# A change to a kernel

A Trainium2 kernel in Tile. Each change is traced through the code before it is run; then its result is given, and at the end why.

## The inputs

From the reference program:

~~~python
D_MODEL = 1024
BATCH = 1
SEQ = 256
DEPTH = 2
CHUNK = 64
Q_BLOCK = 128
MLA_HEADS = 8
Q_LORA = 384
KV_LORA = 256
QK_NOPE = 64
QK_ROPE = 32
V_HEAD = 64
ROPE_THETA = 10000.0
MLSTM_HEADS = 8
MLSTM_HEAD_DIM = 64
MLSTM_W = MLSTM_HEADS * MLSTM_HEAD_DIM
MLSTM_CONV = 4
D_FF = 2816
FFN_CONV = 3
MLA_W = MLA_HEADS * V_HEAD
IN_SIZES = (Q_LORA, KV_LORA, QK_ROPE,
            MLSTM_W, MLSTM_W, MLSTM_W, MLSTM_W,
            MLSTM_HEADS, MLSTM_HEADS,
            D_MODEL, D_MODEL)
IN_COLS = sum(IN_SIZES)
kernel_name = "hybrid_mla_mlstm_convffn_adaln"
_drawn_inputs = setup_inputs
def setup_inputs(seed: int = 0) -> dict:
    key = jax.random.key(seed)
    ks = jax.random.split(key, 32)
    f32 = jnp.float32
    def nrm(k, shape, scale):
        return jax.random.normal(k, shape, f32) * scale
    def gain(k, shape):
        return 1.0 + 0.02 * jax.random.normal(k, shape, f32)
    offsets = jax.random.randint(ks[2], (BATCH, 1), 0, 4096, dtype=jnp.int32)
    positions = offsets + jnp.arange(SEQ, dtype=jnp.int32)[None, :]
    gate_b = jnp.concatenate([
        0.1 * jax.random.normal(ks[12], (DEPTH, MLSTM_HEADS), f32),
        3.0 + 3.0 * jax.random.uniform(ks[13], (DEPTH, MLSTM_HEADS), f32)], axis=-1)
    return {
        "x": nrm(ks[0], (BATCH, SEQ, D_MODEL), 1.0),
        "c": nrm(ks[1], (BATCH, D_MODEL), 1.0),
        "positions": positions,
        "ada_w": nrm(ks[3], (DEPTH, D_MODEL, 6 * D_MODEL), 0.5 * D_MODEL ** -0.5),
        "ada_b": nrm(ks[4], (DEPTH, 6 * D_MODEL), 0.02),
        "norm_mix_w": gain(ks[5], (DEPTH, D_MODEL)),
        "w_in": nrm(ks[6], (DEPTH, D_MODEL, IN_COLS), D_MODEL ** -0.5),
        "q_norm_w": gain(ks[7], (DEPTH, Q_LORA)),
        "kv_norm_w": gain(ks[8], (DEPTH, KV_LORA)),
        "w_uq": nrm(ks[9], (DEPTH, Q_LORA, MLA_HEADS * (QK_NOPE + QK_ROPE)), Q_LORA ** -0.5),
        "w_ukv": nrm(ks[10], (DEPTH, KV_LORA, MLA_HEADS * (QK_NOPE + V_HEAD)), KV_LORA ** -0.5),
        "mlstm_conv_w": nrm(ks[11], (DEPTH, MLSTM_CONV, 2 * MLSTM_W), MLSTM_CONV ** -0.5),
        "mlstm_conv_b": nrm(ks[14], (DEPTH, 2 * MLSTM_W), 0.02),
        "mlstm_gate_b": gate_b,
        "mlstm_head_norm_w": gain(ks[15], (DEPTH, MLSTM_W)),
        "w_br_mla": nrm(ks[16], (DEPTH, MLA_W, D_MODEL), MLA_W ** -0.5),
        "w_br_mlstm": nrm(ks[17], (DEPTH, MLSTM_W, D_MODEL), MLSTM_W ** -0.5),
        "w_out": nrm(ks[18], (DEPTH, D_MODEL, D_MODEL), D_MODEL ** -0.5),
        "norm_ffn_w": gain(ks[19], (DEPTH, D_MODEL)),
        "ffn_w_up": nrm(ks[20], (DEPTH, D_MODEL, 2 * D_FF), D_MODEL ** -0.5),
        "ffn_conv_w": nrm(ks[21], (DEPTH, FFN_CONV, 2 * D_FF), FFN_CONV ** -0.5),
        "ffn_conv_b": nrm(ks[22], (DEPTH, 2 * D_FF), 0.02),
        "ffn_w_down": nrm(ks[23], (DEPTH, D_FF, D_MODEL), D_FF ** -0.5),
        "final_norm_w": gain(ks[24], (D_MODEL,)),
    }
def setup_inputs(seed=0):
    import zlib
    import numpy as np
    out = dict(_drawn_inputs(seed))
    spreads = {}
    factors = {'norm_mix_w': 8.0,
     'q_norm_w': 8.0,
     'kv_norm_w': 8.0,
     'mlstm_conv_b': 64.0,
     'mlstm_head_norm_w': 8.0,
     'norm_ffn_w': 6.136,
     'ffn_conv_b': 6.438,
     'final_norm_w': 8.469}
    for name, (base, spread) in spreads.items():
        noise = np.random.default_rng([zlib.crc32(name.encode()), seed]).standard_normal(out[name].shape)
        drawn = base * np.exp(spread * noise) if base else spread * noise
        out[name] = __import__('jax').numpy.asarray(drawn.astype(out[name].dtype))
    for name, factor in factors.items():
        out[name] = (out[name] * factor).astype(out[name].dtype)
    return out
~~~

## The kernel

This version passes the check below. Parts that the changes do not touch are left out, as marked.

~~~python
import math
from contextlib import ExitStack
import numpy as np
import concourse.bacc as bacc
import concourse.bass as bass
import concourse.tile as tile
from concourse import mybir
from concourse.bass_utils import run_bass_kernel_spmd
F32 = mybir.dt.float32
F32R = mybir.dt.float32r
BF16 = mybir.dt.bfloat16
I32 = mybir.dt.int32
# ... lines 13 to 16 left out
P = 128
T = 256
D = 1024
KB = D // P
DEPTH = 2
NH = 8
# ... lines 23 to 26 left out
_OFF = {}
# ... lines 28 to 30 left out
    _OFF[_k] = _n
    _n += _w
NPP = _n
# ... lines 34 to 40 left out
C_MID = math.fmod(2.0 ** 4 / TWO_PI, 1.0)
D1 = _top_bits(C_MID, 11)
# ... lines 43 to 48 stand in the diff
        self.list, self.raws, self.parts = [], {}, {}
        self.loaded = self.at = 0
# ... lines 51 to 92 stand in the diff
        return self.parts.pop(n)
def hybrid_trunk(ctx, tc, a):
    nc = tc.nc
    pe, act, dve = nc.tensor, nc.scalar, nc.vector
    def pool(name, bufs, space=None):
        if space is None:
# ... lines 99 to 108 stand in the diff
    def nm(s):
        uid[0] += 1
        return f"{s}_{uid[0]}"
    def bank(tag, bufs):
        return psum.tile([P, 512], F32, name=nm(tag), tag=tag, bufs=bufs)
    def mm_bank():
        return bank("mm", 2)
    def aux_bank():
        return bank("aux", 3)
    def num_bank():
        return bank("num", 2)
    def y_bank():
        return bank("yb", 1)
    def w256(dt=F32, tag="w256", bufs=9):
        return work.tile([P, T], dt, name=nm(tag), tag=tag, bufs=bufs)
    def w384(tag="w384", bufs=6):
        return work.tile([P, 384], F32, name=nm(tag), tag=tag, bufs=bufs)
    def w512(tag="w512", bufs=4):
# ... lines 127 to 139 stand in the diff
                next(g)
            except StopIteration:
                sides.remove(g)
    def drain():
        while sides:
            advance()
    def unit(slots, evict=None, ada=()):
        for i, s in enumerate(slots):
            advance()
            W.emit_piece()
            if i in ada:
                pump()
            s()
        if evict is not None:
            spawn(evict)
    def fm_steps(out, w, h, ks, msl, h0=0, start=True, stop=True):
        wh, wl = w
        hh, hl = h
# ... lines 158 to 166 stand in the diff
        tsl = slice(tb * P, tb * P + P)
# ... lines 168 to 189 stand in the diff
                         start=k0 == 0, stop=k0 == 4)
            return run
        return [slot(j, k0) for j in range(2) for k0 in (0, 4)], outs
    mod = [const.tile([P, 48], F32, name=f"mod{l}") for l in range(DEPTH)]
    pp = const.tile([P, DEPTH, NPP], F32, name="pp")
    x = const.tile([P, KB, T], F32, name="x")
    sact = const.tile([P, D], F32, name="sact")
# ... lines 197 to 263 stand in the diff
            q = wt()
            dve.tensor_scalar(q[r_], pr[r_], M0, -M0, ALU.add, ALU.add)
            if first:
                dve.tensor_tensor(f[r_], pr[r_], q[r_], ALU.subtract)
# ... lines 268 to 278 stand in the diff
        dve.scalar_tensor_tensor(f[r_], f[r_], TWO_PI, low[r_], ALU.mult, ALU.add)
        k = wt()
        dve.tensor_scalar(k[r_], f[r_], 1.0 / TWO_PI, M0, ALU.mult, ALU.add)
        dve.tensor_scalar(k[r_], k[r_], -M0, None, ALU.add)
        dve.scalar_tensor_tensor(f[r_], k[r_], -PI_A, f[r_], ALU.mult, ALU.add)
# ... lines 284 to 292 left out
    def rsqrt_cols(v, n):
# ... lines 294 to 297 left out
        scale = 1.0
        for _ in range(3):
            t = small(n)
            y2 = small(n)
            if n <= 2:
                for j in range(n):
                    dve.tensor_scalar(t[:, j:j + 1], y[:, j:j + 1], y[:, j:j + 1], v[:, j:j + 1],
                                      ALU.mult, ALU.mult)
# ... lines 306 to 371 stand in the diff
        AA = mt([P, 2, 16], "AA")
        ealo = mt([P, 2, 8], "ealo")
# ... lines 374 to 396 stand in the diff
                sq = w256()
                act.activation(sq, src, AF.Square)
                dve.tensor_copy(cc_[:, i0 + i, :], src)
                sqs.append(sq)
# ... lines 401 to 407 left out
        def misc_evict(misc):
            act.activation(gt, misc[0:40], AF.Identity, bias=ppc(l, "gb", 0, 0, 40))
            r1 = w256()
            r2 = w256()
            dve.tensor_tensor(r1[64:96], misc[64:96], trig[64:96], ALU.mult)
            dve.tensor_tensor(r2[64:96], misc[96:128], trig[96:128], ALU.mult)
            kr = w256(tag="kr", bufs=1)
            dve.tensor_tensor(kr[64:96], r1[64:96], r2[64:96], ALU.add)
            for p0 in (64, 96):
                nc.gpsimd.dma_start(kall[p0:p0 + 32], kr[64:96].unsqueeze(1).to_broadcast([32, NH, T]))
            o_ = _OFF["hn"]
            dve.tensor_scalar(hnh, pp[:, l, o_:o_ + 4], 0.5, None, ALU.mult)
            yield
        def c_norms():
            v = small(4)
            for c, o, n in ((0, 0, 3), (2, 6, 2)):
# ... lines 424 to 444 stand in the diff
                pe.transpose(b1[:, tb * 40:tb * 40 + 40], gt[:, tb * P:(tb + 1) * P], ident[:40, :40])
# ... lines 446 to 448 left out
            def g8():
                return work.tile([P, 2, 8], F32, name=nm("g8"), tag="g8", bufs=10)
# ... lines 451 to 471 left out
            mg = 1.5 * 2.0 ** 15
# ... lines 473 to 479 stand in the diff
            pe.matmul(cs[:, 16:32], tri, LF[:, 1, :], start=False, stop=True)
            yield
            dve.tensor_copy(CS, cs[:, 0:32].rearrange("p (b g) -> p b g", b=2))
# ... lines 483 to 488 stand in the diff
                pe.transpose(at[0:8, tb * P:(tb + 1) * P], AA[:, tb, 0:8], ident)
            yield
# ... lines 491 to 496 stand in the diff
            for tb in range(2):
                pe.transpose(mt_[:, tb * 8:tb * 8 + 8], M[:, tb * P:(tb + 1) * P], ident[:8, :8])
# ... lines 499 to 503 left out
        def conv_silu(blk0, srcs):
# ... lines 505 to 619 left out
        def mlstm_out(i, nb):
# ... lines 621 to 628 left out
            den = small(8)
# ... lines 630 to 632 left out
            dve.reciprocal(den, den)
            ss = small(8)
            dve.tensor_reduce(ss, sqn, AX.X, ALU.add)
            v = small(8)
# ... lines 637 to 648 stand in the diff
                    pe.transpose(tr[:, b * T + tb * P:b * T + tb * P + P],
                                 hm[:, 4 * tb + 2 * b:4 * tb + 2 * b + 2, :], ident)
            yield
            yy = w512()[:, 0:512]
            dve.scalar_tensor_tensor(v2(yy), tho[:, 2 * i:2 * i + 2, :], 1.0, v2(tr), ALU.add, ALU.mult)
            yield
            for b in range(2):
                blk = 2 * i + b
                act.activation(ylh[:, blk, :], yy[:, b * T:(b + 1) * T], AF.Copy, scale=hnh[:, blk:blk + 1])
            yield
            for b in range(2):
# ... lines 660 to 704 stand in the diff
        def vm_slots(w, b):
            def slot(tb, k0):
                def run():
                    tm_steps(b[:, tb * T:(tb + 1) * T], w, h, range(k0, k0 + 4), tb, slice(0, 256),
                             start=k0 == 0, stop=k0 == 4)
                return run
            return [slot(tb, k0) for tb in range(2) for k0 in (0, 4)]
        def run_filler(i, ada=()):
            w = W.take()
            b = mm_bank()
            if i < 2:
                unit(vm_slots(w, b), vm_evict(i, b), ada)
                return
            def slot(j, k0):
                def run():
                    fm_steps(b[:, j * T:(j + 1) * T], w, h, range(k0, k0 + 4), slice(j * P, (j + 1) * P),
                             start=k0 == 0, stop=k0 == 4)
                return run
            unit([slot(j, k0) for j in range(2) for k0 in (0, 4)], gate_evict(i - 2, b), ada)
        run_filler(0, ada=(0, 2))
        yb = nb = None
        for hd in range(NH):
            if hd % 4 == 0:
# ... lines 728 to 735 stand in the diff
        ml = hpool.tile([P, KB, T], F32R, name=nm("ml"), tag="hl")
        def merge_a(m0, b):
            dst = tga[:, m0:m0 + 2, :]
# ... lines 739 to 747 left out
        for y, merge in (((yah, yal), merge_a), ((ylh, yll), merge_b)):
            for c in range(2):
                w = W.take()
                for q in range(2):
                    b = mm_bank()
                    def slot(j, b=b, w=w, q=q, y=y):
                        def run():
                            fm_steps(b[:, j * T:(j + 1) * T], w, y, range(4),
# ... lines 756 to 773 stand in the diff
            zs = []
            for s, src in enumerate(srcs):
                b = 2 * j + s
                z = w256(tag="z", bufs=4)
                act.activation(z, src, AF.Identity, bias=ppc(l, "fcb", b), scale=ppc(l, "fcw", 3 * b + 2))
# ... lines 779 to 789 left out
            t = w256()
            dve.tensor_tensor(t, g, zs[1], ALU.mult)
# ... lines 792 to 802 stand in the diff
            if s == 0:
                banks[m] = mm_bank()[:, :T]
            def slot(ks, out=banks[m], w=w, s=s):
                def run():
                    fm_steps(out, w, (gh, gl), ks, slice(0, P), h0=hb * s,
# ... lines 808 to 817 stand in the diff
            p, q = 2 * mp, 2 * mp + 1
            order += [(p, 0), (q, 0), (p, 1), (q, 1)] if mp < 3 else [(p, 0), (p, 1), (q, 0), (q, 1)]
        return order
    for l in range(DEPTH):
        for ci in range(7):
# ... lines 823 to 826 left out
        for ci in range(7, 19):
            W.add(a["w_in"][l, ci], KB, 256)
        for k in ("w_bra", "w_brl"):
            for c in range(2):
                W.add(a[k][l, c], 4, 512)
        for c in range(4):
            W.add(a["w_out"][l, c], KB, 256)
        for j in range(FB):
# ... lines 835 to 883 stand in the diff
    return np.moveaxis(v.reshape(v.shape[:-1] + (nb, P)), -1, -2)
def _pack(w, cols):
    K, M = w.shape
    w = w.reshape(K // P, P, M // cols, cols).transpose(2, 1, 0, 3)
    return np.ascontiguousarray(w.reshape(M // cols, P, (K // P) * cols))
# ... lines 889 to 894 left out
    cst = np.zeros((P, 2 * P), np.float32)
# ... lines 896 to 900 left out
    csts = np.zeros((P, 2), np.float32)
    csts[:, 0] = (10000.0 ** (-np.arange(16) / 16.0)).astype(np.float32)[i % 16]
    csts[:, 1] = np.where(i % 32 < 16, -1.0, 1.0)
    sel = np.zeros((40, NH), np.float32)
    for h in range(NH):
        sel[h, h] = 1.0
        sel[32 + h, h] = 1.0
    mrow = np.zeros((1, 2 * P), np.float32)
# ... lines 909 to 913 left out
    cq, ckv, kr, q, k, v, o, im, fm, ga, gl = [np.arange(off[j], off[j + 1]) for j in range(11)]
# ... lines 915 to 918 left out
    cols = []
# ... lines 920 to 928 left out
def _layout(i):
# ... lines 930 to 935 left out
    pp = np.zeros((P, DEPTH, NPP), np.float32)
# ... lines 937 to 940 left out
    for l in range(DEPTH):
# ... lines 942 to 955 left out
        put("fin", l, _blocks(i["final_norm_w"], 8))
# ... lines 957 to 964 stand in the diff
    out["w_ukv"] = per_layer(lambda l: _pack(i["w_ukv"][l][:, ukv_cols], 1024)[0])
    out["w_bra"] = per_layer(lambda l: _pack(i["w_br_mla"][l], 512))
    out["w_brl"] = per_layer(lambda l: _pack(i["w_br_mlstm"][l], 512))
    out["w_out"] = per_layer(lambda l: _pack(i["w_out"][l], 256))
# ... lines 969 to 985 left out
~~~

## The check

Each version is built for the chip and then run in the instruction-level simulator with its race detector on. The run must end, and the outputs must be finite and agree with the reference within bounds. A version can fail by a data race, a semaphore race, a deadlock, NaN or inf, wrong values, a read of memory that it has not written, or a refusal by the build. The simulator fills memory that was never written with NaN and refuses most reads of bytes that still belong to an earlier tile. Tile gives a tile its slot at its first write; tiles of one tag take their slots in the order in which the code first writes them, while other ready work may be reordered; a deadlock over slots is found when the kernel is built. The race detector takes semaphore waits and drains, with what follows from them, as order. Queue order serves between TensorE's matmuls and transposes, except in the row-tile case below; on another engine it does not order a compute instruction's write after an earlier compute instruction's read, whatever the distance. It also counts as data races, when nothing orders them, two engines on one PSUM bank and 32-partition quadrant, reads included; two matmuls from different row tiles of one tiling mode into one bank and quadrant; and two Pool instructions in which different Q7 cores both read or both write the same 16 partitions, the cores being counted from each operand's start partition. A wait on an engine's compute instruction covers its earlier compute instructions. Most reads of SBUF or PSUM bytes last written under another tensor's name are refused, padding included.

## Change 1, to the kernel above

~~~diff
--- before.py
+++ after.py
@@ -43,6 +43,16 @@
 D2 = C_MID - D1
 PI_A = 6.28125
 PI_B = TWO_PI - PI_A
+RSQ_SCALE = -2.0 * (-2.0 * (-2.0) ** 3) ** 3
+class _Part:
+    def __init__(self, nk, m):
+        self.nk, self.m, self.cut, self.tiles = nk, m, (nk + 1) // 2, []
+    def cols(self, i):
+        return (self.cut if i == 0 else self.nk - self.cut) * self.m
+    def at(self, k, sl):
+        i = int(k >= self.cut)
+        o = (k - i * self.cut) * self.m
+        return self.tiles[i][:, o + sl.start:o + sl.stop]
 class _Weights:
     def __init__(self, nc, raw, hi, lo, nm, ahead):
         self.nc, self.raw, self.hi, self.lo, self.nm, self.ahead = nc, raw, hi, lo, nm, ahead
@@ -51,42 +61,59 @@
         self.pieces = []
     def add(self, src, nk, m):
         self.list.append((src, nk, m))
-    def raw_tile(self, src, cols):
-        t = self.raw.tile([P, 2048], F32, name=self.nm("raw"), tag="raw")
-        self.nc.sync.dma_start(t[:, :cols], src)
-        return t
     def load_to(self, n):
         while self.loaded < min(n, len(self.list)):
             src, nk, m = self.list[self.loaded]
-            self.raws[self.loaded] = self.raw_tile(src, nk * m)
+            part = _Part(nk, m)
+            c0 = 0
+            for i in range(2):
+                c = part.cols(i)
+                t = self.raw.tile([P, 1024], F32, name=self.nm("raw"), tag="raw")
+                self.nc.sync.dma_start(t[:, :c], src[:, c0:c0 + c])
+                part.tiles.append(t)
+                c0 += c
+            self.raws[self.loaded] = part
             self.loaded += 1
-    def queue_split(self, n):
+    def queue_split(self, n, spare=None):
         if n >= len(self.list) or n in self.parts:
             return
         self.load_to(n + 1)
         src, nk, m = self.list[n]
         raw = self.raws.pop(n)
-        hi = self.hi.tile([P, 2048], F32R, name=self.nm("whi"), tag="whi")
-        lo = self.lo.tile([P, 2048], F32R, name=self.nm("wlo"), tag="wlo")
-        cols = nk * m
-        cut = (nk + 1) // 2 * m
-        def piece(c0, c1):
+        hi, lo = _Part(nk, m), _Part(nk, m)
+        def piece(i):
             def emit():
-                self.nc.scalar.copy(hi[:, c0:c1], raw[:, c0:c1])
-                self.nc.vector.tensor_tensor(lo[:, c0:c1], raw[:, c0:c1], hi[:, c0:c1].bitcast(F32),
-                                             ALU.subtract)
+                c = raw.cols(i)
+                r = raw.tiles[i][:, :c]
+                if spare:
+                    h = spare.tile([P, 1024], F32R, name=self.nm("shi"))
+                    l = spare.tile([P, 1024], F32R, name=self.nm("slo"))
+                else:
+                    h = self.hi.tile([P, 1024], F32R, name=self.nm("whi"), tag="whi")
+                    l = self.lo.tile([P, 1024], F32R, name=self.nm("wlo"), tag="wlo")
+                self.nc.scalar.copy(h[:, :c], r)
+                self.nc.vector.tensor_tensor(l[:, :c], r, h[:, :c].bitcast(F32), ALU.subtract)
+                hi.tiles.append(h)
+                lo.tiles.append(l)
             return emit
-        self.pieces += [piece(0, cut), piece(cut, cols)]
-        self.parts[n] = (hi[:, :cols].rearrange("p (k m) -> p k m", k=nk),
-                         lo[:, :cols].rearrange("p (k m) -> p k m", k=nk))
+        self.pieces += [piece(0), piece(1)]
+        self.parts[n] = (hi, lo)
     def emit_piece(self):
         if self.pieces:
             self.pieces.pop(0)()
+    def flush(self):
+        while self.pieces:
+            self.emit_piece()
+    def take_now(self, spare):
+        n = self.at
+        self.queue_split(n, spare)
+        self.flush()
+        self.at += 1
+        return self.parts.pop(n)
     def take(self):
         n = self.at
         self.queue_split(n)
-        while self.pieces:
-            self.emit_piece()
+        self.flush()
         self.at += 1
         self.load_to(n + 1 + self.ahead)
         self.queue_split(n + 1)
@@ -99,10 +126,12 @@
             return ctx.enter_context(tc.tile_pool(name=name, bufs=bufs))
         return ctx.enter_context(tc.tile_pool(name=name, bufs=bufs, space=space))
     const = pool("const", 1)
-    wraw = pool("wraw", 3)
-    whi = pool("whi", 3)
-    wlo = pool("wlo", 2)
+    wraw = pool("wraw", 5)
+    wada = pool("wada", 2)
+    whi = pool("whi", 5)
+    wlo = pool("wlo", 4)
     hpool = pool("hpool", 1)
+    upool = pool("upool", 1)
     work = pool("work", 1)
     psum = pool("psum", 1, PSUM)
     uid = [0]
@@ -127,13 +156,19 @@
         return work.tile([P, 520], F32, name=nm(tag), tag=tag, bufs=bufs)
     def small(n, dt=F32, bufs=16):
         return work.tile([P, n], dt, name=nm("sm"), tag=f"sm{n}", bufs=bufs)
+    def u_tile(tag):
+        return upool.tile([P, KB, T + 2], F32R, name=nm(tag), tag=tag)
     def v2(t):
         return t.rearrange("p (n t) -> p n t", n=2)
     W = _Weights(nc, wraw, whi, wlo, nm, ahead=2)
     sides = []
-    background = []
+    background, later, done = [], [], set()
     def spawn(g):
         sides.append(g)
+    def delayed(n, g):
+        for _ in range(n):
+            yield
+        yield from g
     def advance():
         for g in list(sides):
             try:
@@ -158,9 +193,9 @@
         for i, k in enumerate(ks):
             first = start and i == 0
             last = stop and i == len(ks) - 1
-            pe.matmul(out, wh[:, k, msl], hh[:, h0 + k, :], start=first, stop=False)
-            pe.matmul(out, wh[:, k, msl], hl[:, h0 + k, :], start=False, stop=False)
-            pe.matmul(out, wl[:, k, msl], hh[:, h0 + k, :], start=False, stop=last)
+            pe.matmul(out, wh.at(k, msl), hh[:, h0 + k, :], start=first, stop=False)
+            pe.matmul(out, wh.at(k, msl), hl[:, h0 + k, :], start=False, stop=False)
+            pe.matmul(out, wl.at(k, msl), hh[:, h0 + k, :], start=False, stop=last)
     def tm_steps(out, w, h, ks, tb, csl, start=True, stop=True):
         wh, wl = w
         hh, hl = h
@@ -168,22 +203,24 @@
         for i, k in enumerate(ks):
             first = start and i == 0
             last = stop and i == len(ks) - 1
-            pe.matmul(out, hh[:, k, tsl], wh[:, k, csl], start=first, stop=False)
-            pe.matmul(out, hl[:, k, tsl], wh[:, k, csl], start=False, stop=False)
-            pe.matmul(out, hh[:, k, tsl], wl[:, k, csl], start=False, stop=last)
-    def pair_slots(w, h, first=False):
-        if first:
-            outs = [mm_bank()[:, :T], mm_bank()[:, :T]]
-            def slot(ks, start, stop):
+            pe.matmul(out, hh[:, k, tsl], wh.at(k, csl), start=first, stop=False)
+            pe.matmul(out, hl[:, k, tsl], wh.at(k, csl), start=False, stop=False)
+            pe.matmul(out, hh[:, k, tsl], wl.at(k, csl), start=False, stop=last)
+    def pair_slots(w, h, outs=None, split=False):
+        if outs:
+            def slot(ks):
                 def run():
                     for k in ks:
                         for j in range(2):
                             fm_steps(outs[j], w, h, [k], slice(j * P, (j + 1) * P),
                                      start=k == 0, stop=k == KB - 1)
                 return run
-            return [slot(range(2 * i, 2 * i + 2), 0, 0) for i in range(4)], outs
-        b = mm_bank()
-        outs = [b[:, :T], b[:, T:2 * T]]
+            return [slot(range(2 * i, 2 * i + 2)) for i in range(4)], outs
+        if split:
+            outs = [mm_bank()[:, :T], mm_bank()[:, :T]]
+        else:
+            b = mm_bank()
+            outs = [b[:, :T], b[:, T:2 * T]]
         def slot(j, k0):
             def run():
                 fm_steps(outs[j], w, h, range(k0, k0 + 4), slice(j * P, (j + 1) * P),
@@ -197,67 +234,63 @@
     def ppc(l, key, i, p0=0, p1=P):
         o = _OFF[key] + i
         return pp[p0:p1, l, o:o + 1]
-    half_open = []
+    def ada_block(l, ci, tiles):
+        raw = tiles.tile([P, D], F32, name=nm("ada"), tag="ada")
+        nc.sync.dma_start(raw, a["ada"][l, ci])
+        dve.scalar_tensor_tensor(raw, raw, 0.5, sact, ALU.mult, ALU.mult, accum_out=mod[l][:, ci:ci + 1])
     def pump():
-        if half_open:
-            raw, l, ci = half_open.pop()
-            b = 1
-        elif background:
-            l, ci = background.pop(0)
-            raw = W.raw_tile(a["ada"][l, ci], 2048)
-            b = 0
-            half_open.append((raw, l, ci))
-        else:
+        if not background:
             return
-        v = raw[:, b * D:(b + 1) * D]
-        dve.scalar_tensor_tensor(v, v, 0.5, sact, ALU.mult, ALU.mult,
-                                 accum_out=mod[l][:, 2 * ci + b:2 * ci + b + 1])
-        if b and ci % 4 == 3:
-            s = ci // 4
+        l, ci = background.pop(0)
+        ada_block(l, ci, wada)
+        if ci % 8 == 7:
+            s = ci // 8
             cols = mod[l][:, 8 * s:8 * s + 8]
             o = _OFF["adab"] + 8 * s
             dve.tensor_tensor(cols, cols, pp[:, l, o:o + 8], ALU.add)
+            done.add((l, s))
             if s == 2:
                 dve.tensor_scalar(cols, cols, 0.5, None, ALU.mult)
     setup_stack = ExitStack()
     setup = setup_stack.enter_context(tc.tile_pool(name="setup", bufs=1))
-    posi = setup.tile([P, T], I32, name="posi")
-    nc.sync.dma_start(posi[64:128, :], a["pos"])
-    csts = setup.tile([P, 2], F32, name="csts")
-    nc.sync.dma_start(csts, a["csts"])
+    trig = const.tile([P, T], F32, name="trig")
+    trigq = const.tile([P, T], F32, name="trigq")
+    csts = const.tile([P, 2], F32, name="csts")
     crep = setup.tile([P, D], F32, name="crep")
     nc.sync.dma_start(crep, a["c"])
     nc.sync.dma_start(x, a["x"])
+    nc.scalar.dma_start(trigq[64:128, :].bitcast(I32), a["pos"])
+    nc.scalar.dma_start(csts, a["csts"])
     cst = const.tile([P, 2 * P], F32, name="cst")
-    nc.scalar.dma_start(cst, a["cst"])
-    nc.scalar.dma_start(pp, a["pp"])
+    nc.sync.dma_start(cst, a["cst"])
+    nc.sync.dma_start(pp, a["pp"])
     ident = cst[:, 0:P]
     tri = cst[:, P:2 * P]
+    identq = const.tile([P, P], F32, name="identq")
+    dve.tensor_scalar(identq, ident, 1.0 / RSQ_SCALE, None, ALU.mult)
     ones = const.tile([P, P], F32, name="ones")
     dve.memset(ones, 1.0)
     halfpi = const.tile([P, 1], F32, name="halfpi")
     dve.memset(halfpi, math.pi / 2)
     act.activation(sact, crep, AF.Tanh, scale=0.5)
     dve.scalar_tensor_tensor(sact, sact, 1.0, crep, ALU.add, ALU.mult)
-    trig = const.tile([P, T], F32, name="trig")
-    trigq = const.tile([P, T], F32, name="trigq")
     qscale = 96.0 ** -0.5
     def rotary_tables():
         r_ = slice(64, 128)
         M0 = 1.5 * 2.0 ** 23
         def wt():
-            return setup.tile([P, T], F32, name=nm("ang"), tag="ang", bufs=6)
+            return w256()
         ang = wt()
-        dve.tensor_scalar(ang[r_], posi[r_], csts[64:128, 0:1], None, ALU.mult)
+        dve.tensor_scalar(ang[r_], trigq[r_].bitcast(I32), csts[64:128, 0:1], None, ALU.mult)
         big = wt()
         dve.tensor_scalar(big[r_], ang[r_], M0 * 2.0 ** 16, -M0 * 2.0 ** 16, ALU.add, ALU.add)
         rem = wt()
         dve.tensor_tensor(rem[r_], ang[r_], big[r_], ALU.subtract)
         mid = wt()
         dve.tensor_scalar(mid[r_], rem[r_], M0 * 2.0 ** 4, -M0 * 2.0 ** 4, ALU.add, ALU.add)
-        low = setup.tile([P, T], F32, name="ang_low")
+        low = wt()
         dve.tensor_tensor(low[r_], rem[r_], mid[r_], ALU.subtract)
-        f = setup.tile([P, T], F32, name="ang_f")
+        f = wt()
         def turns(src, c, first):
             pr = wt()
             dve.tensor_scalar(pr[r_], src[r_], c, None, ALU.mult)
@@ -268,11 +301,14 @@
             else:
                 dve.tensor_tensor(pr[r_], pr[r_], q[r_], ALU.subtract)
                 dve.tensor_tensor(f[r_], f[r_], pr[r_], ALU.add)
+        yield
         turns(big, C1 * 2.0 ** -16, True)
+        yield
         turns(big, C2 * 2.0 ** -16, False)
         dve.scalar_tensor_tensor(f[r_], big[r_], C3 * 2.0 ** -16, f[r_], ALU.mult, ALU.add)
         turns(mid, D1 * 2.0 ** -4, False)
         dve.scalar_tensor_tensor(f[r_], mid[r_], D2 * 2.0 ** -4, f[r_], ALU.mult, ALU.add)
+        yield
         q = wt()
         dve.tensor_scalar(q[r_], f[r_], M0, -M0, ALU.add, ALU.add)
         dve.tensor_tensor(f[r_], f[r_], q[r_], ALU.subtract)
@@ -306,66 +342,116 @@
             else:
                 dve.tensor_tensor(t, y, y, ALU.mult)
                 dve.tensor_tensor(t, t, v, ALU.mult)
-            dve.scalar_tensor_tensor(y2, t, -3.0 * scale * scale, y, ALU.add, ALU.mult)
+            last = dve.scalar_tensor_tensor(y2, t, -3.0 * scale * scale, y, ALU.add, ALU.mult)
             scale = -2.0 * scale ** 3
             y = y2
-        return y, 1.0 / scale
-    def bcast_diag(y, n):
-        y, f = y
-        dg = w512()
+        assert scale == RSQ_SCALE
+        return y, last.ins
+    def bcast_mm(y, n):
+        bc = aux_bank()
         for j in range(n):
-            dve.tensor_scalar(dg[:, j * P:(j + 1) * P], ident, y[:, j:j + 1], f, ALU.mult, ALU.mult)
-        return dg
-    def bcast_mm(dg, n):
-        bc = aux_bank()
-        pe.matmul(bc[:, :n * P], ones, dg[:, :n * P], start=True, stop=True)
+            pe.matmul(bc[:, j * P:(j + 1) * P], y[:, j:j + 1].to_broadcast([P, P]), identq,
+                      start=True, stop=True)
         return bc
     def stat_mm(stat, k, sq):
         for tb in range(2):
             c = tb * KB + k
             pe.matmul(stat[:, c:c + 1], sq[:, tb * P:(tb + 1) * P], ones[:, 0:1], start=True, stop=True)
-    def x_rstd(stat):
+    class _Norm:
+        pass
+    def norm_start(l=None, wkey=None, sh=None, sc=None):
+        n = _Norm()
+        n.l, n.sh, n.stat, n.left = l, sh, num_bank(), KB
+        n.rs = n.h = n.u = None
+        if l is not None:
+            assert done >= {(l, sh), (l, sc)}
+            o = _OFF[wkey]
+            n.am = const.tile([P, 8], F32, name=nm("am"), tag="am", bufs=2)
+            dve.scalar_tensor_tensor(n.am, mod[l][:, 8 * sc:8 * sc + 8], 1.0, pp[:, l, o:o + 8],
+                                     ALU.add, ALU.mult)
+            uh, ul = n.u = u_tile("ua"), u_tile("ub")
+            shs = mod[l][:, 8 * sh:8 * sh + 8].unsqueeze(2).to_broadcast([P, KB, 2])
+            act.copy(uh[:, :, T:T + 2], shs)
+            dve.tensor_tensor(ul[:, :, T:T + 2], shs, uh[:, :, T:T + 2].bitcast(F32), ALU.subtract)
+        return n
+    def x_evict(b, src, gate, n):
+        dve.scalar_tensor_tensor(x[:, b, :], src, gate, x[:, b, :], ALU.mult, ALU.add)
+        yield
+        if n.u:
+            uh, ul = n.u
+            am = n.am[:, b:b + 1]
+            act.activation(uh[:, b, :T], x[:, b, :], AF.Copy, scale=am)
+        sq = w256()
+        act.activation(sq, x[:, b, :], AF.Square)
+        yield
+        if n.u:
+            dve.scalar_tensor_tensor(ul[:, b, :T], x[:, b, :], am, uh[:, b, :T].bitcast(F32),
+                                     ALU.mult, ALU.subtract)
+        stat_mm(n.stat, b, sq)
+        n.left -= 1
+    def rs_cols(stat):
         v = small(2)
         dve.tensor_reduce(v, stat[:, :2 * KB].rearrange("p (b k) -> p b k", b=2), AX.X, ALU.add)
         dve.tensor_scalar(v, v, 1.0 / D, EPS, ALU.mult, ALU.add)
-        return bcast_mm(bcast_diag(rsqrt_cols(v, 2), 2), 2)
-    def x_evict(b, src, gate, stat):
-        dve.scalar_tensor_tensor(x[:, b, :], src, gate, x[:, b, :], ALU.mult, ALU.add)
+        return rsqrt_cols(v, 2)[0]
+    def rs_tile(y):
+        bc = bcast_mm(y, 2)
+        rs = work.tile([P, T], F32, name=nm("rs"), tag="rs", bufs=1)
+        act.copy(rs, bc[:, :T])
+        return rs
+    def norm_rest(n):
+        while n.left:
+            yield
+        y = rs_cols(n.stat)
+        for _ in range(3):
+            yield
+        n.rs = rs_tile(y)
+        if n.l is None:
+            return
         yield
-        sq = w256()
-        act.activation(sq, x[:, b, :], AF.Square)
-        yield
-        stat_mm(stat, b, sq)
-    def split_h(t, hh, hl):
-        act.copy(hh, t)
-        dve.tensor_tensor(hl, t, hh.bitcast(F32), ALU.subtract)
-    def x_norm(l, wkey, sh, sc, rs):
-        o = _OFF[wkey]
-        am = small(8)
-        dve.scalar_tensor_tensor(am, mod[l][:, 8 * sc:8 * sc + 8], 1.0, pp[:, l, o:o + 8],
-                                 ALU.add, ALU.mult)
         hh = hpool.tile([P, KB, T], F32R, name=nm("hh"), tag="hh")
         hl = hpool.tile([P, KB, T], F32R, name=nm("hl"), tag="hl")
         ts = {}
         for k in range(KB + 1):
             if k < KB:
                 ts[k] = w256()
-                bias = mod[l][:, 8 * sh + k:8 * sh + k + 1]
-                dve.scalar_tensor_tensor(ts[k], x[:, k, :], am[:, k:k + 1], rs[:, :T], ALU.mult, ALU.mult)
+                bias = mod[n.l][:, 8 * n.sh + k:8 * n.sh + k + 1]
+                dve.scalar_tensor_tensor(ts[k], x[:, k, :], n.am[:, k:k + 1], n.rs, ALU.mult, ALU.mult)
                 act.activation(hh[:, k, :], ts[k], AF.Identity, bias=bias)
             if k:
-                bias = mod[l][:, 8 * sh + k - 1:8 * sh + k]
+                bias = mod[n.l][:, 8 * n.sh + k - 1:8 * n.sh + k]
                 dve.scalar_tensor_tensor(hl[:, k - 1, :], ts[k - 1], bias, hh[:, k - 1, :].bitcast(F32),
                                          ALU.add, ALU.subtract)
-        return hh, hl
-    def mixer(l, mx, rs):
+            if k % 3 == 2:
+                yield
+        n.h = hh, hl
+    def norm_h(n):
+        while n.h is None:
+            advance()
+        return n.h
+    def u_banks(i):
+        outs = (mm_bank(), mm_bank()) if i == 0 else (num_bank(), y_bank())
+        return [b[:, :T + 2] for b in outs]
+    def u_evict(n, outs, then):
+        while n.rs is None:
+            yield
+        ts = []
+        for o in outs:
+            shc = small(1)
+            act.copy(shc, o[:, T:T + 1])
+            t = w256()
+            dve.tensor_tensor(t, o[:, :T], n.rs, ALU.mult)
+            ts.append((t, shc))
+        for t, shc in ts:
+            dve.tensor_scalar(t, t, shc, None, ALU.add)
+        yield from then([t for t, _ in ts])
+    def mixer(l, n, begun):
         def sub(name):
             st = ExitStack()
             return st, st.enter_context(tc.tile_pool(name=f"{name}{l}", bufs=1, reuse_waits="tile"))
         def mt(shape, name, dt=F32):
             return mx.tile(shape, dt, name=nm(name), tag=name)
-        h = x_norm(l, "nm", 0, 1, rs)
-        gt = mt([40, T], "gt")
+        mx_stack, mx = sub("mx")
         II = mt([P, 2, 16], "II")
         LF = mt([P, 2, 16], "LF")
         CS = mt([P, 2, 16], "CS")
@@ -374,23 +460,20 @@
         floor = mt([P, 2, 8], "floor")
         vaug = mt([P, 2, NH, 65], "vaug")
         gs = mt([P, 2, 40], "gs")
-        ats = mt([8, T], "ats")
-        M = mt([8, T], "M")
         hnh = mt([P, 4], "hnh")
         qm = mt([P, 4, T], "qm")
         km = mt([P, 4, T], "km")
         tho = mt([P, 4, T], "tho")
-        tga = mt([P, 8, T], "tga")
-        yah = mt([P, 4, T], "yah", F32R)
-        yal = mt([P, 4, T], "yal", F32R)
         kall = mt([P, NH, T], "kall")
         qall = mt([P, NH, T], "qall")
         vv = mt([P, 2, 512], "vv")
         stA, sA = sub("cqkv")
-        ch = sA.tile([P, 5, T], F32R, name=nm("ch"), tag="ch")
-        cl = sA.tile([P, 5, T], F32R, name=nm("cl"), tag="cl")
+        gt = sA.tile([40, T], F32, name=nm("gt"), tag="gt")
+        ats = sA.tile([8, T], F32, name=nm("ats"), tag="ats")
+        M = sA.tile([8, T], F32, name=nm("M"), tag="M")
         cc_ = sA.tile([P, 5, T], F32, name=nm("cqkv"), tag="cqkv")
-        cbank = num_bank()
+        cbank = bank("aux", 3)
+        ch, cl = [], []
         def c_evict(i0, srcs):
             sqs = []
             for i, src in enumerate(srcs):
@@ -424,21 +507,24 @@
                 dve.tensor_reduce(v[:, c:c + 2], cbank[:, o:o + 2 * n].rearrange("p (b k) -> p b k", b=2),
                                   AX.X, ALU.add)
                 dve.tensor_scalar(v[:, c:c + 2], v[:, c:c + 2], 1.0 / (n * P), EPS, ALU.mult, ALU.add)
-            dg = bcast_diag(rsqrt_cols(v, 4), 4)
-            yield
-            bc = bcast_mm(dg, 4)
-            yield
+            y, _ = rsqrt_cols(v, 4)
+            yield
+            yield
+            bc = bcast_mm(y, 4)
+            yield
+            ch.append(u_tile("ua")[:, 0:5, :T])
+            cl.append(u_tile("ub")[:, 0:5, :T])
             ts = []
             for i in range(5):
                 t = w256()
                 wcol = ppc(l, "qn", i) if i < 3 else ppc(l, "kvn", i - 3)
                 bsl = bc[:, 0:T] if i < 3 else bc[:, T:2 * T]
                 dve.scalar_tensor_tensor(t, cc_[:, i, :], wcol, bsl, ALU.mult, ALU.mult)
-                act.copy(ch[:, i, :], t)
+                act.copy(ch[0][:, i, :], t)
                 ts.append(t)
             yield
             for i in range(5):
-                dve.tensor_tensor(cl[:, i, :], ts[i], ch[:, i, :].bitcast(F32), ALU.subtract)
+                dve.tensor_tensor(cl[0][:, i, :], ts[i], ch[0][:, i, :].bitcast(F32), ALU.subtract)
         def gates():
             b1 = aux_bank()
             for tb in range(2):
@@ -473,7 +559,8 @@
             for src, dst in ((lf, LF), (iT, II)):
                 dve.tensor_scalar(dst[:, :, 0:8], src, mg, -mg, ALU.add, ALU.add)
                 dve.tensor_tensor(dst[:, :, 8:16], src, dst[:, :, 0:8], ALU.subtract)
-            yield
+            for _ in range(6):
+                yield
             cs = aux_bank()
             pe.matmul(cs[:, 0:16], tri, LF[:, 0, :], start=True, stop=True)
             pe.matmul(cs[:, 16:32], ones, LF[:, 0, :], start=True, stop=False)
@@ -483,6 +570,7 @@
             dve.tensor_tensor(AA, II, CS, ALU.subtract)
             act.activation(ealo, AA[:, :, 8:16], AF.Exp)
             yield
+            yield
             dve.tensor_copy(vaug[:, :, :, 64], ealo)
             at = aux_bank()
             for tb in range(2):
@@ -491,6 +579,7 @@
             dve.tensor_copy(ats, at[0:8, :T])
             dve.tensor_tensor_scan(M, ats, ats, 0.0, ALU.max, ALU.max)
             act.copy(mr[0:8], M)
+            yield
             yield
             dve.tensor_tensor(mr[32:40], M, mr[0:8].bitcast(F32), ALU.subtract)
             mt_ = aux_bank()
@@ -637,12 +726,13 @@
             dve.tensor_tensor(v, den, den, ALU.mult)
             dve.tensor_tensor(v, v, ss, ALU.mult)
             dve.tensor_scalar(v, v, 1.0 / 64, EPS, ALU.mult, ALU.add)
-            y, f = rsqrt_cols(v, 8)
+            y, _ = rsqrt_cols(v, 8)
             fac = small(8)
-            dve.scalar_tensor_tensor(fac, den, f, y, ALU.mult, ALU.mult)
+            dve.scalar_tensor_tensor(fac, den, 1.0 / RSQ_SCALE, y, ALU.mult, ALU.mult)
             hm = w512()[:, 0:512].rearrange("p (h d) -> p h d", h=8)
             dve.tensor_tensor(hm, num, fac.unsqueeze(2).to_broadcast([P, 8, 64]), ALU.mult)
-            yield
+            for _ in range(3):
+                yield
             tr = aux_bank()
             for tb in range(2):
                 for b in range(2):
@@ -660,45 +750,58 @@
                 blk = 2 * i + b
                 dve.scalar_tensor_tensor(yll[:, blk, :], yy[:, b * T:(b + 1) * T], hnh[:, blk:blk + 1],
                                          ylh[:, blk, :].bitcast(F32), ALU.mult, ALU.subtract)
-        slots, outs = pair_slots(W.take(), h, first=True)
-        unit(slots, c_evict(0, outs))
-        slots, outs = pair_slots(W.take(), h)
-        unit(slots, c_evict(2, outs), ada=(2,))
-        slots, outs = pair_slots(W.take(), h)
-        unit(slots, c_evict(4, outs[:1]), ada=(2,))
-        spawn(misc_evict(outs[1]))
+        if begun:
+            h = begun[0]
+            for i in range(2):
+                spawn(c_evict(2 * i, begun[1][i]))
+            spawn(c_evict(4, begun[1][2][:1]))
+            spawn(misc_evict(begun[1][2][1]))
+            spawn(conv_silu(0, begun[1][3]))
+        else:
+            spawn(norm_rest(n))
+            for i in range(2):
+                slots, outs = pair_slots(W.take(), n.u, u_banks(i))
+                unit(slots, u_evict(n, outs, lambda ts, i=i: c_evict(2 * i, ts)))
+            h = norm_h(n)
+            slots, outs = pair_slots(W.take(), h, [mm_bank()[:, :T], mm_bank()[:, :T]])
+            unit(slots, c_evict(4, outs[:1]))
+            spawn(misc_evict(outs[1]))
         for i in range(4):
-            slots, outs = pair_slots(W.take(), h)
-            unit(slots, conv_silu(2 * i, outs))
+            if i or not begun:
+                slots, outs = pair_slots(W.take(), h)
+                unit(slots, conv_silu(2 * i, outs))
             if i == 0:
-                spawn(c_norms())
-                spawn(gates())
+                spawn(delayed(2 if begun else 0, c_norms()))
+                spawn(delayed(2 if begun else 0, gates()))
         for c in range(2):
             w = W.take()
             for hp in range(2):
-                b = mm_bank()
+                b = num_bank()
                 def slot(j, b=b, w=w, hp=hp):
                     def run():
-                        fm_steps(b[:, j * T:(j + 1) * T], w, (ch, cl), range(3),
+                        fm_steps(b[:, j * T:(j + 1) * T], w, (ch[0], cl[0]), range(3),
                                  slice((2 * hp + j) * P, (2 * hp + j + 1) * P))
                     return run
                 unit([slot(0), slot(1)], uq_evict(4 * c + 2 * hp, b))
         w = W.take()
         for hp in range(2):
             b = mm_bank()
-            def slot():
+            def slot(b=b, hp=hp):
                 for j in range(2):
-                    fm_steps(b[:, j * T:(j + 1) * T], w, (ch, cl), range(2),
+                    fm_steps(b[:, j * T:(j + 1) * T], w, (ch[0], cl[0]), range(2),
                              slice((2 * hp + j) * P, (2 * hp + j + 1) * P), h0=3)
             unit([slot], uk_evict(hp, b))
-        ckv = (ch[:, 3:5, :], cl[:, 3:5, :])
+        ckv = (ch[0][:, 3:5, :], cl[0][:, 3:5, :])
         for tb in range(2):
-            b = mm_bank()
-            def slot():
+            b = num_bank()
+            def slot(b=b, tb=tb):
                 tm_steps(b, w, ckv, range(2), tb, slice(512, 1024))
             unit([slot], uv_evict(tb, b))
         stA.close()
         st2, s2 = sub("mls")
+        tga = u_tile("ua").bitcast(F32)[:, :, :T]
+        ya = u_tile("ub")
+        yah, yal = ya[:, 0:4, :T], ya[:, 4:8, :T]
         tgl = s2.tile([P, 8, T], F32, name=nm("tgl"), tag="tgl")
         ylh = s2.tile([P, 4, T], F32R, name=nm("ylh"), tag="ylh")
         yll = s2.tile([P, 4, T], F32R, name=nm("yll"), tag="yll")
@@ -728,8 +831,8 @@
                 yb = y_bank()
                 nb = (num_bank(), num_bank())
             spawn(mlstm_head(hd, nb))
-            spawn(mla_head(hd, yb))
-            run_filler(1 + hd, ada=(0, 1, 2))
+            spawn(delayed(2, mla_head(hd, yb)))
+            run_filler(1 + hd, ada=(0, 2))
         for i in range(9, 12):
             run_filler(i, ada=(0, 2))
         mh = hpool.tile([P, KB, T], F32R, name=nm("mh"), tag="hh")
@@ -756,18 +859,25 @@
                                      slice((2 * q + j) * P, (2 * q + j + 1) * P))
                         return run
                     unit([slot(0), slot(1)], merge(4 * c + 2 * q, b), ada=(0,))
-        stat = num_bank()
+        assert (l, 2) in done
+        n = norm_start(l, "nf", 3, 4)
+        late = []
         for c in range(4):
-            slots, outs = pair_slots(W.take(), (mh, ml))
-            unit(slots, ada=(0, 2) if c < 3 else ())
+            slots, outs = pair_slots(W.take(), (mh, ml), split=(c in (0, 3)))
+            if c == 0:
+                slots = [slots[0], slots[2], slots[1], slots[3]]
             for j in range(2):
                 m = 2 * c + j
-                spawn(x_evict(m, outs[j], mod[l][:, 16 + m:17 + m], stat))
-        drain()
+                ev = x_evict(m, outs[j], mod[l][:, 16 + m:17 + m], n)
+                unit(slots[2 * j:2 * j + 2], ev if c else None, ada=(0,) if c < 3 else ())
+                late.append(ev)
+                if c == 0 and j == 1:
+                    for g in late:
+                        spawn(g)
         st2.close()
-        return x_rstd(stat)
-    def ffn(l, fx, rs):
-        h = x_norm(l, "nf", 3, 4, rs)
+        mx_stack.close()
+        return n
+    def ffn(l, fx, n):
         gh = fx.tile([P, FB, T], F32R, name=nm("gh"), tag="gh")
         gl = fx.tile([P, FB, T], F32R, name=nm("gl"), tag="gl")
         def evict(j, srcs):
@@ -792,11 +902,19 @@
             act.copy(gh[:, j, :], t)
             yield
             dve.tensor_tensor(gl[:, j, :], t, gh[:, j, :].bitcast(F32), ALU.subtract)
+        spawn(norm_rest(n))
         for j in range(FB):
-            slots, outs = pair_slots(W.take(), h, first=(j == 0))
+            if j < 2:
+                slots, outs = pair_slots(W.take(), n.u, u_banks(j))
+                unit(slots, u_evict(n, outs, lambda ts, j=j: evict(j, ts)))
+                continue
+            h = norm_h(n)
+            slots, outs = pair_slots(W.take(), h, [mm_bank()[:, :T], mm_bank()[:, :T]] if j == 2 else None)
             unit(slots, evict(j, outs), ada=(3,) if j % 2 else ())
         hb = FB // 2
-        stat = num_bank()
+        while len(background) > len(later):
+            pump()
+        n = norm_start(l + 1, "nm", 0, 1) if l + 1 < DEPTH else norm_start()
         banks = {}
         for m, s in down_order():
             w = W.take()
@@ -808,10 +926,9 @@
                              start=s == 0 and ks[0] == 0, stop=s == 1 and ks[-1] == hb - 1)
                 return run
             unit([slot(range(0, 4)), slot(range(4, 8)), slot(range(8, hb))],
-                 x_evict(m, banks[m], mod[l][:, 40 + m:41 + m], stat) if s else None,
-                 ada=(1,) if s else (0, 2))
-        drain()
-        return x_rstd(stat)
+                 x_evict(m, banks[m], mod[l][:, 40 + m:41 + m], n) if s else None,
+                 ada=(1,))
+        return n
     def down_order():
         order = []
         for mp in range(KB // 2):
@@ -835,49 +952,94 @@
             W.add(a["w_up"][l, j], KB, 256)
         for m, s in down_order():
             W.add(a["w_down"][l, m, s], FB // 2, P)
-    stat = num_bank()
-    rotary_tables()
-    for k in range(KB):
-        sq = w256()
-        act.activation(sq, x[:, k, :], AF.Square)
-        stat_mm(stat, k, sq)
-    rs = x_rstd(stat)
-    background.extend((0, ci) for ci in (4, 5, 6, 7))
-    for _ in range(8):
-        pump()
-    background.extend((0, ci) for ci in (0, 1, 2, 3))
-    for _ in range(8):
-        pump()
+    mrow = setup.tile([1, 2 * P], F32, name="mrow")
+    nc.scalar.dma_start(mrow, a["mrow"])
+    self32 = setup.tile([40, NH], F32, name="self32")
+    nc.scalar.dma_start(self32, a["sel"])
     cst2 = setup.tile([P, 384], F32, name="cst2")
     nc.scalar.dma_start(cst2, a["mask"])
-    self32 = setup.tile([40, NH], F32, name="self32")
-    nc.scalar.dma_start(self32, a["sel"])
-    mrow = setup.tile([1, 2 * P], F32, name="mrow")
-    nc.scalar.dma_start(mrow, a["mrow"])
-    identr = const.tile([P, P], F32R, name="identr")
-    act.copy(identr, ident)
-    maskr = const.tile([P, 384], F32R, name="maskr")
-    act.copy(maskr, cst2)
     selr = const.tile([40, NH], F32R, name="selr")
     act.copy(selr, self32)
     mrowb = const.tile([1, 2 * P], BF16, name="mrowb")
     act.copy(mrowb, mrow)
     mr = const.tile([40, T], F32R, name="mr")
     dve.memset(mr.bitcast(F32), 0.0)
+    act_c = const.tile([P, KB], F32, name="act_c")
+    ccol = setup.tile([P, KB], F32, name="ccol")
+    nc.scalar.dma_start(ccol, a["ccol"])
+    act.activation(act_c, ccol, AF.Tanh, scale=0.5)
+    dve.scalar_tensor_tensor(act_c, act_c, 1.0, ccol, ALU.add, ALU.mult)
+    dve.tensor_scalar(act_c, act_c, 0.5, None, ALU.mult)
+    stat = aux_bank()
+    for k in range(KB):
+        sq = w256()
+        act.activation(sq, x[:, k, :], AF.Square)
+        stat_mm(stat, k, sq)
+    rs = rs_tile(rs_cols(stat))
+    ada0 = setup_stack.enter_context(tc.tile_pool(name="ada0", bufs=4))
+    wset = setup_stack.enter_context(tc.tile_pool(name="wset", bufs=1))
+    hh = hpool.tile([P, KB, T], F32R, name=nm("hh"), tag="hh")
+    hl = hpool.tile([P, KB, T], F32R, name=nm("hl"), tag="hl")
+    m0 = mod[0]
+    ob, on = _OFF["adab"], _OFF["nm"]
+    shb = y_bank()
+    begun = []
+    W0 = []
+    for k in range(KB):
+        fresh = {0: 2, 2: 1, 4: 1}.get(k, 0)
+        for _ in range(fresh):
+            W.load_to(W.at + 1)
+            W0.append(W.take_now(wset if len(W0) > 1 else None))
+            get = (mm_bank, num_bank, aux_bank, aux_bank)[len(begun)]
+            begun.append([get()[:, :T] for _ in range(2 if len(begun) < 3 else 1)])
+        raw = ada0.tile([P, D], F32, name=nm("ada"), tag="ada")
+        nc.sync.dma_start(raw, a["ada0"][k])
+        ada_block(0, 8 + k, wada)
+        for i in range(KB):
+            pe.matmul(shb[:, k:k + 1], raw[:, i * P:(i + 1) * P], act_c[:, i:i + 1],
+                      start=i == 0, stop=i == KB - 1)
+        dve.tensor_tensor(m0[:, k:k + 1], shb[:, k:k + 1], pp[:, 0, ob + k:ob + k + 1], ALU.add)
+        dve.scalar_tensor_tensor(m0[:, 8 + k:9 + k], m0[:, 8 + k:9 + k], pp[:, 0, ob + 8 + k:ob + 9 + k],
+                                 ones[:, 0:1], ALU.add, ALU.add)
+        dve.tensor_tensor(m0[:, 8 + k:9 + k], m0[:, 8 + k:9 + k], pp[:, 0, on + k:on + k + 1], ALU.mult)
+        t = w256()
+        dve.scalar_tensor_tensor(t, x[:, k, :], m0[:, 8 + k:9 + k], rs, ALU.mult, ALU.mult)
+        act.activation(hh[:, k, :], t, AF.Identity, bias=m0[:, k:k + 1])
+        dve.scalar_tensor_tensor(hl[:, k, :], t, m0[:, k:k + 1], hh[:, k, :].bitcast(F32),
+                                 ALU.add, ALU.subtract)
+        for u, (w, outs) in enumerate(zip(W0, begun)):
+            new = u >= len(W0) - fresh
+            for j, out in enumerate(outs):
+                fm_steps(out, w, (hh, hl), range(0 if new else k, k + 1), slice(j * P, (j + 1) * P),
+                         start=new or k == 0, stop=k == KB - 1)
+    identr = const.tile([P, P], F32R, name="identr")
+    act.copy(identr, ident)
+    maskr = const.tile([P, 384], F32R, name="maskr")
+    act.copy(maskr, cst2)
+    begun[3].append(y_bank()[:, :T])
+    fm_steps(begun[3][1], W0[3], (hh, hl), range(KB), slice(P, 2 * P))
     setup_stack.close()
+    n = None
+    spawn(rotary_tables())
     for l in range(DEPTH):
-        for s in (2, 4, 3, 5) :
-            background.extend((l, 4 * s + i) for i in range(4))
+        for s in (2, 4, 3, 5):
+            if l == 0:
+                background.extend((l, 8 * s + i) for i in range(8))
         if l + 1 < DEPTH:
             for s in (1, 0):
-                background.extend((l + 1, 4 * s + i) for i in range(4))
-        with tc.tile_pool(name=f"mx{l}", bufs=1, reuse_waits="tile") as mx:
-            rs = mixer(l, mx, rs)
+                background.extend((l + 1, 8 * s + i) for i in range(8))
+            later.extend((l + 1, 8 * s + i) for s in (2, 4, 3, 5) for i in range(8))
+            background.extend(later)
+        else:
+            later.clear()
+        n = mixer(l, n, ((hh, hl), begun) if l == 0 else None)
         with tc.tile_pool(name=f"fx{l}", bufs=1, reuse_waits="tile") as fx:
-            rs = ffn(l, fx, rs)
+            n = ffn(l, fx, n)
+    spawn(norm_rest(n))
+    drain()
     for k in range(KB):
         t = w256()
-        dve.scalar_tensor_tensor(t, x[:, k, :], ppc(0, "fin", k), rs[:, :T], ALU.mult, ALU.mult)
+        dve.scalar_tensor_tensor(t, x[:, k, :], ppc(0, "fin", k), n.rs, ALU.mult, ALU.mult)
         nc.sync.dma_start(a["out"][:, k, :], t)
 def _blocks(v, nb):
     v = np.asarray(v)
@@ -957,8 +1119,9 @@
     out["pp"] = pp
     def per_layer(f):
         return np.stack([f(l) for l in range(DEPTH)])
-    out["ada"] = per_layer(lambda l: np.ascontiguousarray(
-        i["ada_w"][l].T.reshape(24, 2, P, D).transpose(0, 2, 1, 3).reshape(24, P, 2 * D)))
+    out["ccol"] = np.ascontiguousarray(i["c"].reshape(KB, P).T)
+    out["ada0"] = _pack(i["ada_w"][0][:, :D], P)
+    out["ada"] = per_layer(lambda l: np.ascontiguousarray(i["ada_w"][l].T).reshape(48, P, D))
     win_cols, uq_cols, ukv_cols = _w_in_columns(), _w_uq_columns(), _w_ukv_columns()
     out["w_in"] = per_layer(lambda l: _pack(_take(i["w_in"][l], win_cols), 256))
     out["w_uq"] = per_layer(lambda l: _pack(i["w_uq"][l][:, uq_cols], 512))
~~~

### Trace

1. Hunks in order.
   - `RSQ_SCALE`, `_Part`, `_Weights`: weights are held as two half tiles `[P, 1024]`. `take_now` gains a spare pool.
   - Pools: `wraw` 5, `wada` 2, `whi` 5, `wlo` 4, and a new `upool` with tags `ua` and `ub`.
   - `delayed` and `done` are new. `fm_steps` and `tm_steps` index with `wh.at`. `pair_slots` takes `outs` or `split`.
   - The adaLN pump goes one block at a time. `csts` moves to const, and positions land in `trigq`.
   - `rotary_tables` becomes a generator, with `w256` temporaries.
   - `bcast_mm` uses a broadcast stationary operand. `norm_start`, `x_evict`, `norm_rest`, `u_banks` and `u_evict` replace `x_norm`.
   - Mixer: `begun` path, `ch`/`cl`/`tga`/`ya` in `upool`, `cbank` in `aux`, more yields.
   - ffn: `n` replaces `rs`. The top level interleaves adaLN with the first four units.

2. `_Part` indexing. With nk=8, m=256: cut 4, `at(5, sl)` gives i=1, o=256, inside 1024 columns. With nk=3, m=512 (`w_uq`): cut 2, so halves of 1024 and 512; k=2 gives i=1, o=0. With nk=2, m=1024: cut 1. With nk=11, m=128 (`w_down`): cut 6, halves of 768 and 640. All fit, and each emitted piece fills the columns later read.

3. PSUM tags. Banks are mm 2 + aux 3 + num 2 + yb 1 = 8. In the top-level loop `begun[0]` takes both mm banks, `begun[1]` both num banks, `begun[2]` two aux and `begun[3]` the third aux, after `stat` and the `rs_tile` bank have been read. The second `y_bank()` waits for the last read of `shb`, the k=7 `tensor_tensor`, which does not depend on it.

4. Could `cbank` starve? Its first write is in the second segment of `c_evict`, while the aux slots belong to `begun[2]` and `begun[3]`. The readers `c_evict(4)` and `misc_evict` consume `begun[2]` in their first segments and need no aux slot to do so. A slot comes free, so no cycle is visible here.

5. adaLN asserts. Background order for l=0 is s=2, 4, 3, 5. The pumps are 2 from `run_filler(0)`, 16 from eight heads, 6 from fillers 9 to 11, and 8 from the merge units: 32. Before `norm_start(l, "nf", 3, 4)` 24 are needed, so the assert holds. In ffn, `while len(background) > len(later): pump()` makes sure that s=1 and 0 for the next layer are finished.

6. `upool` reuse. `norm_start` writes `uh[:, :, T:T + 2]` under tag `ua` while the last merge generator has only been spawned. The new tile needs the old `tga` released. The merges read `tga` and write `mh`/`ml`, none of which depends on `uh`, and other ready work may be scheduled first. This reads as a wait and not a cycle.

7. `ch` is a list filled inside `c_norms`. With `begun`, it starts at the third advance and fills `cl` a handful of advances later, while units i=1..3 supply 12. The reads `ch[0]`, `cl[0]` come after that.

8. Rotary tables: who writes `trig` before its first read? Previously `rotary_tables()` was called directly at top level and finished before the mixer. Now the code has `spawn(rotary_tables())`, and `spawn` only does `sides.append(g)`. The body runs in pieces, one per `advance()`.
   - Piece 1 ends at the `yield` before `turns(big, C1 * 2.0 ** -16, True)`; it makes `ang`, `big`, `rem`, `mid`, `low`.
   - Piece 2 is the C1 turns. Piece 3 is C2, C3, D1, D2 and ends at the third added `yield`.
   - Piece 4 reduces `f` with `q` and `PI_A`. The lines that follow are left out, but the tables need this reduced `f`, so `trig` can be written in piece 4 at the earliest.

9. When is `trig` read? For l=0, `begun` is set, so the mixer spawns `c_evict(0)`, `c_evict(2)`, `c_evict(4)`, then `misc_evict(begun[1][2][1])`, then `conv_silu(0, ...)`. No `advance()` lies between `spawn(rotary_tables())` and these: the mixer's opening lines only make tiles, and i=0 of the conv loop skips its unit and only spawns `delayed(2, c_norms())` and `delayed(2, gates())`. The first `advance()` is in `unit` at i=1, slot 0.

10. That first advance steps each generator once. Rotary runs piece 1. `misc_evict` has no yield before its end, so it runs whole: `dve.tensor_tensor(r1[64:96], misc[64:96], trig[64:96], ALU.mult)`, the `trig[96:128]` product, `kr`, and the two DMAs into `kall`. Only three advances later does the generator reach the writes of `trig`.

11. Does anything else fill `trig` at partitions 64 to 127? It is a fresh `const.tile([P, T], F32, name="trig")`. The position DMA goes to `trigq[64:128, :]`, another tile. No memset of `trig` is printed, and the left-out rotary tail lies after the yields. Could the dependency tracker put the later write first? Accesses are tracked in traced order, so the read before the write becomes write-after-read: the write is held behind the read. Scheduling cannot mend it.

12. Is `misc_evict` perhaps delayed? Of the generators spawned before that first advance, `delayed(2, ...)` wraps only `c_norms` and `gates`; `spawn(misc_evict(begun[1][2][1]))` is bare. The fault therefore occurs on every schedule.

13. Remaining places. `csts` moved to const, so its read after `setup_stack.close()` is safe. The positions in `trigq` are read in piece 1, before any overwrite of `trigq`. `bcast_mm` writes disjoint 128-column regions with `start=True` each; the Trainium skill says `first_mm` clears bits and not data, so finished columns survive. `stat_mm` columns are single matmuls, safe the same way. `uh[:, :, :T+2]` gives 258 moving columns, below 512. The two-column tail of `uh`/`ul` is written in `norm_start` before `u_banks` units read it.

14. Weighing: the slot waits of steps 4 and 6 appear to resolve, and nothing printed shows an illegal operand. The certain fault is the read of `trig` in the first `misc_evict`, ahead of the rotary generator's writes. In memory filled with NaN it would otherwise spread through `kr` and `kall`, but the unwritten read is met first. The forecast is a refused read of memory never written.

Verdict before the run: it reads memory that it has not written, or goes out of bounds (chance of passing: 5 in 100).

### Result

The version read memory that it had not written, or went out of bounds.

~~~text
RuntimeError: Attempt to read data for sbuf tensor trig_90 (id: 11) accessed memory that's uninitialized
~~~

## Trying a fix

Steps 8 to 12 found this fault. The message's `trig_90` is the const tile `trig`, uninitialized when the bare-spawned `misc_evict` multiplies by `trig[64:96]`. A repair must hold the products until the fourth `advance()`, yet leave `gt` written early, because `delayed(2, gates())` reads it at the third.

~~~diff
--- before.py
+++ after.py
@@ -491,4 +491,6 @@
         def misc_evict(misc):
             act.activation(gt, misc[0:40], AF.Identity, bias=ppc(l, "gb", 0, 0, 40))
+            for _ in range(3 if begun else 0):
+                yield
             r1 = w256()
             r2 = w256()
~~~

The rotary generator is first in `sides` and its three printed yields end it at the fourth advance; the products now follow it in that same advance, while `gt` is still written at the first. The `begun[2]` bank in `aux` is held three advances longer, but `cbank` and `b1` can take the slots of `begun[2][0]` and likely `begun[3][0]`. The second layer is unchanged. A slot cycle or another fault hidden behind this one remains the main risk. Chance of passing: 66 in 100.

The patched version passed the check.

The run confirms that holding the `trig` products back three advances, with `gt` still written at the first, passes the check; the patched version was not run on a chip. It cures the read before the write and keeps the spawned, interleaved rotary generator. It gives up the early release of the `begun[2]` bank holding `misc`. The count of 3 is tied by hand to the generator's yields, and it also needs the generator to stand before `misc_evict` in `sides`. Holding the products back is one repair and not, as "must" had it, the only one: running the generator to its end before the first `advance()` of the mixer would also put the writes first, at the price of the interleaving with the mixer. The forecast's slot of `begun[3][0]` was a guess at left-out lines.

## Why change 1 failed

The rule, from the check: for most reads, SBUF bytes must be written before they are read, as here for `trig`, and a spawned generator writes nothing until `advance()` reaches the piece that holds the write. Before change 1 the plain call `rotary_tables()` at top level finished before the mixer was traced, which protected every reader of `trig`.

A chip would be harmed (not run): in the program as traced the read precedes the write, so `kr` and `kall` would be computed from whatever bytes SBUF held in `trig`.

The trace in hindsight. Steps 8 to 11 decided it, and they hold. The pump count of step 5 also holds: 2 + 16 + 6 + 8 = 32.

Step 8 rests on the left-out rotary tail for where `trig` is written, and step 4 on left-out lines of `c_evict` for the first write of `cbank`; step 6 rests partly on left-out merge lines. The patched version, which keeps those lines, settles the slot doubts of steps 4 and 6 for the build and the simulator, though with the `misc` bank released later. The trace named no second fault, and the run showed none. What it left unsaid is that `gates`, delayed by 2, reads `gt` at the third advance, so `misc_evict` could not simply be delayed whole until the fourth.

To carry over. When a table builder that was a plain call becomes a spawned generator, count the advances to the last write that each reader needs and compare with the advance that runs the read, especially for a reader whose body has no yield before the read. Where both fall in the same advance, the order in `sides` decides. Before delaying such a reader, check who reads what it writes.
